# A change to a kernel

A Trainium2 kernel in raw Bass. Each change is traced through the code before it is run; then its result is given, and at the end why.

## The inputs

From the reference program:

~~~python
D_MODEL = 1024
BATCH = 1
SEQ = 256
DEPTH = 2
HEAD_DIM = 64
D_MIX = D_MODEL
A_WIDTH = D_MIX // 4
A_GROUPS = A_WIDTH // HEAD_DIM
CHUNK = 128
B_WIDTH = D_MIX // 2
B_HEADS = B_WIDTH // HEAD_DIM
DILATED_PATTERNS = ((128, 1), (512, 4), (2048, 16))
C_WIDTH = D_MIX - A_WIDTH - B_WIDTH
C_HEADS = C_WIDTH // HEAD_DIM
RET_CHUNK = 128
ROPE_BASE = 10000.0
IN_COLS = 2 * A_WIDTH + 3 * B_WIDTH + 4 * C_WIDTH
N_GROUPS = 4
EXPERTS_PER_GROUP = 4
N_EXPERTS = N_GROUPS * EXPERTS_PER_GROUP
TOP_K_INNER = 2
EXPERT_HIDDEN = D_MODEL // 2
EPS = 1e-6
kernel_name = 'hybrid_gmlp_dilated_retention_hmoe'
_drawn_inputs = setup_inputs
def setup_inputs(seed: int = 0) -> dict:
    key = jax.random.key(seed)
    ks = jax.random.split(key, 20)
    L, D = DEPTH, D_MODEL
    def nrm(k, shape, scale):
        return scale * jax.random.normal(k, shape, jnp.float32)
    return {
        'x': nrm(ks[0], (BATCH, SEQ, D), 1.0),
        'norm1': 1.0 + nrm(ks[1], (L, D), 0.05),
        'w_in': nrm(ks[2], (L, D, IN_COLS), D ** -0.5),
        'a_ln_g': 1.0 + nrm(ks[3], (L, A_WIDTH), 0.05),
        'a_ln_b': nrm(ks[4], (L, A_WIDTH), 0.02),
        'a_ws': nrm(ks[5], (L, A_GROUPS, CHUNK, CHUNK), CHUNK ** -0.5),
        'a_bs': 1.0 + nrm(ks[6], (L, A_GROUPS, CHUNK), 0.1),
        'ret_gn': 1.0 + nrm(ks[7], (L, C_WIDTH), 0.05),
        'w_out': nrm(ks[8], (L, D_MIX, D), D_MIX ** -0.5),
        'norm2': 1.0 + nrm(ks[9], (L, D), 0.05),
        'router_g': nrm(ks[10], (L, D, N_GROUPS), D ** -0.5),
        'router_gb': nrm(ks[11], (L, N_GROUPS), 0.01),
        'router_e': nrm(ks[12], (L, D, N_EXPERTS), D ** -0.5),
        'router_eb': nrm(ks[13], (L, N_EXPERTS), 0.01),
        'w_gate': nrm(ks[14], (L, N_EXPERTS, D, EXPERT_HIDDEN), D ** -0.5),
        'w_up': nrm(ks[15], (L, N_EXPERTS, D, EXPERT_HIDDEN), D ** -0.5),
        'w_down': nrm(ks[16], (L, N_EXPERTS, EXPERT_HIDDEN, D), EXPERT_HIDDEN ** -0.5),
        'final_norm': 1.0 + nrm(ks[17], (D,), 0.05),
    }
def setup_inputs(seed=0):
    import zlib
    import numpy as np
    out = dict(_drawn_inputs(seed))
    spreads = {}
    factors = {'a_ln_b': 4.402, 'router_gb': 2.902}
    for name, (base, spread) in spreads.items():
        noise = np.random.default_rng([zlib.crc32(name.encode()), seed]).standard_normal(out[name].shape)
        drawn = base * np.exp(spread * noise) if base else spread * noise
        out[name] = jnp.asarray(drawn.astype(out[name].dtype))
    for name, factor in factors.items():
        out[name] = (out[name] * factor).astype(out[name].dtype)
    return out
~~~

## The kernel

This version passes the check below. Parts that the changes do not touch are left out, as marked.

~~~python
import numpy as np
import concourse.bass as bass
from concourse import mybir
from contextlib import ExitStack
F32 = mybir.dt.float32
F32R = mybir.dt.float32r
I32 = mybir.dt.int32
ALU = mybir.AluOpType
ACT = mybir.ActivationFunctionType
AX = mybir.AxisListType
P = 128
D = 1024
SEQ = 256
DEPTH = 2
T = SEQ // P
DC = D // P
HD = 64
# ... lines 18 to 20 left out
A_W, B_W, C_W = D // 4, D // 2, D // 4
# ... lines 22 to 35 left out
CONST_PARTS = [("ident", P), ("ones", P), ("logc", 3 * P), ("decay", 4 * 2 * P), ("cos", SEQ), ("sin", SEQ), ("swap", P),
# ... lines 37 to 43 left out
def constant_table():
# ... lines 45 to 50 left out
    def logc(t, s):
# ... lines 52 to 54 left out
    put("logc", np.concatenate([logc(i, i), logc(i + P, np.arange(SEQ))], 1))
    g = 1.0 - 2.0 ** (-5.0 - np.arange(4))
    dist = np.concatenate([i[None, :] - i[:, None], P + i[None, :] - i[:, None]], 1)
    put("decay", np.where(dist[:, None, :] >= 0, g[None, :, None] ** np.maximum(dist, 0)[:, None, :], 0) * HD ** -0.5)
    half = HD // 2
    inv = np.float32(10000.0) ** (-np.arange(half, dtype=np.float32) / np.float32(half))
    ang = (np.arange(SEQ, dtype=np.float32)[None, :] * inv.astype(np.float32)[i % half, None]).astype(np.float32)
# ... lines 62 to 64 left out
    for m in range(P):
        if m % HD < half:
# ... lines 67 to 77 left out
    def __init__(self, sem, turn, start=0):
        self.sem, self.turn, self.start = sem, turn, start
    def at(self, i, k):
        return i * self.turn + (k + self.start)
# ... lines 82 to 85 left out
def hybrid_trunk(nc, x_in, norm1, w_in, a_ln_g, a_ln_b, a_ws, a_bs, ret_gn, w_out, norm2, router_g, router_gb,
                 router_e, router_eb, w_gate, w_up, w_down, final_norm, table, out):
    ctx = ExitStack()
    with ctx:
# ... lines 90 to 102 left out
        hT_parts = [over(f"hT_part{k}", [P, DC, SEQ], gate_a_at + 4 * k * DC * SEQ) for k in range(2)]
        piece_hi = [over("piece_hi0", [P, DC, COLS], gate_a_at + 4 * 2 * DC * SEQ)]
# ... lines 105 to 116 left out
        hT = sb("hT", [P, DC, SEQ])
        sb("xT_rest", [P, DC, GROUP_SLOTS - SEQ])
# ... lines 119 to 124 left out
        at = 0
        def shared(cols):
            nonlocal at
            at += cols
            return gate_b[:, at - cols:at]
        qkb = shared(8 * SEQ).rearrange("p (c t) -> p c t", c=8)
        vb = shared(T * B_W).rearrange("p (t n) -> p t n", t=T)
        qkc = shared(4 * SEQ).rearrange("p (c t) -> p c t", c=4)
        rot = shared(4 * SEQ).rearrange("p (c t) -> p c t", c=4)
        probsT = shared(2 * 12 * P)
        hT_first = probsT[:, 0:DC * SEQ].rearrange("p (c t) -> p c t", c=DC)
        probsT = probsT.rearrange("p (k b j t) -> p k b j t", k=2, b=3, j=4)
        scores = sb("scores", [P, 4, 3 * P])
# ... lines 138 to 144 left out
        mix_a = [over("mix_a_hi", [P, 2, SEQ], nc.sbuf_base - 4 * 4 * P)]
        sgate = sb("sgate", [P, T, C_W])
        wsT = sb("wsT", [P, 4, P])
        mix_a.append(over("mix_a_lo", [P, 2, SEQ], nc.sbuf_base - 4 * 4 * P))
# ... lines 149 to 161 left out
        q_scale = sb("q_scale", [P, T])
# ... lines 163 to 180 left out
        more = sb("more", [P, 3])
# ... lines 182 to 190 left out
        heT = scores.rearrange("p j s -> p (j s)")[:, 0:HID].rearrange("p (c s) -> p c s", c=HC)
        mixedT = [scores.rearrange("p j s -> p (j s)")[:, 0:D].rearrange("p (c t) -> p c t", c=DC), work0.rearrange("p (c t) -> p c t", c=DC)]
        psum = ctx.enter_context(nc.psum_tensor("psum", [P, 8, 512], F32))
# ... lines 194 to 207 left out
        turned = signal("turned", 10)
        turn_copied_a, turn_copied_d = signal("turn_copied_a", 6), signal("turn_copied_d", 6)
# ... lines 210 to 212 left out
        proj_copied_a, proj_copied_d = signal("proj_copied_a", 6), signal("proj_copied_d", 4)
# ... lines 214 to 223 left out
        spatial_done, gated_a = signal("spatial_done", 1), signal("gated_a", 1)
        out_done = signal("out_done", 2 * T)
        x_hi_ready, x_lo_ready = signal("x_hi_ready", 2 * T), signal("x_lo_ready", 2 * T)
        routed, second_routed, route_args, route_exps = signal("routed", 1), signal("second_routed", 1), signal("route_args", 1), signal("route_exps", 1)
        assigned, items_ready = signal("assigned", T), signal("items_ready", 1)
        first_ranked, ranked = signal("first_ranked", 1), signal("ranked", 1)
        range_zeroed, last_zeroed = signal("range_zeroed", 1), signal("last_zeroed", 1)
        settled = signal("settled", 0)
        picked, ranks_cut = signal("picked", 2 * T), signal("ranks_cut", 1)
        gathered, xT_ready, xT_ready_d = signal("gathered", 2 * DC), signal("xT_ready", 2 * DC), signal("xT_ready_d", DC)
        pick_turned, pickT_ready = signal("pick_turned", 1, 1), signal("pickT_ready", 1)
        scales_ready = signal("scales_ready", 1)
        gate_loaded = [[signal(f"gate_loaded{o}{b}", 32) for b in range(2)] for o in range(2)]
        up_loaded = [signal(f"up_loaded{b}", 16) for b in range(2)]
        down_loaded = [signal(f"down_loaded{b}", 32) for b in range(2)]
        gated, upped, gate_tanh = signal("gated", 2, 8), signal("upped", 2, 8), signal("gate_tanh", 1)
        gate_open = signal("gate_open", 1)
        he_ready, he_turned, heT_ready = signal("he_ready", 1), signal("he_turned", 1), signal("heT_ready", 1)
        downed, y_summed = signal("downed", 2, 8), signal("y_summed", 1)
        y_hi_ready, y_lo_ready = signal("y_hi_ready", 2), signal("y_lo_ready", 2, 2)
        scattered, x_added = signal("scattered", 4), signal("x_added", 4, 3)
        VSTEPS = 130
        v_step = signal("v_step", VSTEPS)
        v_last = signal("v_last", 0)
        gained, last_rstd = signal("gained", 1), signal("last_rstd", 1)
        out_ready, out_stored = [signal(f"out_ready{t}", 2) for t in range(T)], [signal(f"out_stored{t}", 32) for t in range(T)]
        final_loaded = signal("final_loaded", 16)
        w_in_p = w_in.rearrange("l (p c) n -> l p c n", c=DC)
        w_out_p = w_out.rearrange("l (c p) n -> l p c n", c=DC)
        gate_d = w_gate.rearrange("l (q e) (p c) n -> (l q) p e c n", e=2, c=DC)
        up_d = w_up.rearrange("l (q e) (p c) n -> (l q) p e c n", e=2, c=DC)
        down_d = w_down.rearrange("l (q e) (p c) n -> (l q) p e c n", e=2, c=HC)
        BQ, BK, ZA, CQK, CVG, BV = range(6)
        PIECE_BANK = (0, 4, 0, 2, 0, 0)
        PIECE_AFTER = {ZA: BQ + 1, CQK: BK + 1, CVG: ZA + 1, BV: CVG + 1}
        PIECE_COL = {BQ: 2 * A_W, BK: 2 * A_W + B_W, CQK: 2 * A_W + 3 * B_W, ZA: 0, BV: 2 * A_W + 2 * B_W,
                     CVG: 2 * A_W + 3 * B_W + 2 * C_W}
        SPLIT = {BK: 0, ZA: 1, CQK: 2, CVG: 3, BV: 4, 6: 5, 7: 6}
        HI_BUFFER = {BK: 1, ZA: 0, CQK: 1, CVG: 0, BV: 1, 6: 0, 7: 1}
        HI_AFTER = {CQK: BK + 1, CVG: ZA + 1, BV: CQK + 1, 6: CVG + 1, 7: BV + 1}
# ... lines 264 to 269 left out
        def half_slots(b):
            return slice(b * HALF_SLOTS, (b + 1) * HALF_SLOTS)
# ... lines 272 to 288 left out
        def _(sp):
            sp.dma_start(x[:], x_in.rearrange("b (t p) d -> p (b t) d", p=P)).then_inc(x_loaded.sem, 16)
            sp.wait_ge(range_zeroed.sem, 1)
            for l in range(DEPTH):
                first = 0 if l == 0 else sp.value_load(items[0:1, 1:2], min_val=0, max_val=4 * PAIRS * DEPTH)
                def load_piece(j, src):
# ... lines 295 to 301 left out
                    if j == BQ:
                        for b in range(2):
                            half = slice(None), slice(4 * b, 4 * b + 4), slice(None)
# ... lines 305 to 307 left out
                def load_halves(dst, src, loaded, used, g, q, back=0, halves=(0, 1), experts=(0, 1)):
                    for b in halves:
# ... lines 310 to 316 left out
                        if dst is down_w:
                            part = slice(2 * b, 2 * b + 2), slice(None)
                        else:
                            part = slice(4 * b, 4 * b + 4), slice(None)
# ... lines 321 to 344 left out
                def pair(g):
                    return sp.snap((g & (PAIRS - 1)) + l * PAIRS)
                def load_gate(g, o):
                    load_halves(gate_w[o], gate_d, gate_loaded[o], gated, g, pair(g), 2)
                def load_up(g):
                    load_halves(up_w, up_d, up_loaded, upped, g, pair(g), 1)
                def load_down(g):
                    load_halves(down_w, down_d, down_loaded, downed, g, pair(g), 1)
# ... lines 353 to 373 left out
        def _(pool):
            def load_mix_params(l):
                row = lambda a: a[bass.ds(l, 1), :]
# ... lines 377 to 380 left out
                for dst, src in [
                        (bs[:], a_bs[bass.ds(l, 1)].rearrange("l g t -> (l t) g")),
                        (ln_g[:], row(a_ln_g).to_broadcast([P, A_W])),
                        (ln_b[:], row(a_ln_b).to_broadcast([P, A_W])),
                        (gn_g[:], row(ret_gn).to_broadcast([P, C_W]))]:
                    pool.dma_start(dst, src).then_inc(mix_params_loaded.sem, 16)
            load_mix_params(0)
            for l in range(DEPTH):
                pool.wait_ge(summed.sem, summed.at(l, 1))
                row = lambda a: a[bass.ds(l, 1), :]
                for dst, src in [
# ... lines 392 to 394 left out
                        (rb[:, 0:GROUPS], row(router_gb).to_broadcast([P, GROUPS])),
                        (rb[:, GROUPS:ROUTE], row(router_eb).to_broadcast([P, EXPERTS]))]:
                    pool.dma_start(dst, src).then_inc(route_params_loaded.sem, 16)
                pool.wait_ge(route_params_loaded.sem, route_params_loaded.at(l, route_params_loaded.turn))
                pool.tensor_tensor(rw[:], rw[:], gain2[:].unsqueeze(2).to_broadcast([P, DC, ROUTE]), ALU.mult).then_inc(rw_scaled.sem, 1)
# ... lines 400 to 404 left out
            pool.dma_start(C("decay"), final_norm.rearrange("(a n) -> a n", a=1).to_broadcast([P, D])).then_inc(final_loaded.sem, 16)
        @block.scalar
        def _(act):
# ... lines 408 to 412 left out
            for l in range(DEPTH):
                first = 0 if l == 0 else act.value_load(items[0:1, 1:2], min_val=0, max_val=4 * PAIRS * DEPTH)
                def copy_turned(t, b):
                    act.wait_ge(turned.sem, turned.at(l, 7 + 2 * t + b))
# ... lines 417 to 428 left out
                def copy_tokens_of(j, k):
                    act.wait_ge(projected.sem, projected.at(l, j + 1))
                    for t in range(T):
                        ins = act.activation(vb[:, t, :], psum[:, PIECE_BANK[j] + t, :], ACT.Copy, scale=rstd_in[:, t:t + 1])
                    ins.then_inc(tokens_copied.sem, 1)
                def exps(k, heads=range(4)):
                    act.wait_ge(masked.sem, masked.at(l, k + 1))
                    for j in heads:
                        act.activation(scores[:, j, 0:P], scores[:, j, 0:P], ACT.Exp, bias=nmax[:, k, j:j + 1],
                                       accum_out=denom[:, k, j:j + 1])
                        ins = act.activation(scores[:, j, P:3 * P], scores[:, j, P:3 * P], ACT.Exp,
# ... lines 440 to 442 left out
                def copy_probs(k):
                    act.wait_ge(probs_turned.sem, probs_turned.at(l, k + 1))
                    for b in (range(3) if k == 0 else (0, 2)):
                        ins = act.activation(probsT[:, k, b].rearrange("p j t -> p (j t)"), psum[:, 4 + b, :], ACT.Copy)
                    ins.then_inc(probs_copied_a.sem, 1)
                act.wait_ge(gain1_loaded.sem, gain1_loaded.at(l, 16))
                for b in range(2):
                    act.wait_ge(turned.sem, turned.at(l, b + 1))
# ... lines 451 to 458 left out
                act.wait_ge(turn_copied_d.sem, turn_copied_d.at(l, 2))
# ... lines 460 to 463 left out
                act.activation(qkb[:, 0:2, :], psum[:, 0:2, 0:SEQ], ACT.Copy).then_inc(proj_copied_a.sem, 1)
                split_hi(ZA)
                act.wait_ge(rstd_in_ready.sem, rstd_in_ready.at(l, 1))
                copy_tokens_of(BK, 0)
                split_hi(CQK)
                copy_piece(ZA, za[:, 0, :], rstd_in[:, 0:1])
                act.wait_ge(proj_copied_d.sem, proj_copied_d.at(l, ZA + 1))
                act.wait_ge(proj_copied_a.sem, proj_copied_a.at(l, ZA))
                act.activation(work0[:], za.rearrange("p t n -> p (t n)"), ACT.Square).then_inc(gelu_squared.sem, 1)
                act.wait_ge(gelu_arg.sem, gelu_arg.at(l, 1))
                act.activation(work1[:], work0[:], ACT.Tanh, scale=GELU_CUBE * float(np.sqrt(2.0 / np.pi))).then_inc(gelu_tanh.sem, 1)
                exps(0)
                split_hi(CVG)
                copy_tokens_of(CQK, 1)
                copy_probs(0)
                act.wait_ge(tokens_turned.sem, tokens_turned.at(l, 2))
                act.activation(qkc.rearrange("p c t -> p (c t)"), psum[:, PIECE_BANK[CQK]:PIECE_BANK[CQK] + 2, :].rearrange("p b n -> p (b n)"),
                               ACT.Copy).then_inc(proj_copied_a.sem, 1)
                split_hi(BV)
                def mixed_hi(dst, bank):
                    act.activation(dst, psum[:, bank, :].rearrange("p (c t) -> p c t", c=2), ACT.Copy).then_inc(hT_hi_ready.sem, 1)
                act.wait_ge(turned.sem, turned.at(l, 5))
                mixed_hi(mix_a[0][:], 7)
                exps(1, (0, 1))
                copy_piece(CVG, vgc[:, 0, :], rstd_in[:, 0:1])
                exps(1, (2, 3))
                act.wait_ge(proj_copied_d.sem, proj_copied_d.at(l, CVG))
                act.wait_ge(proj_copied_a.sem, proj_copied_a.at(l, CVG))
                act.activation(work2.rearrange("p (t n) -> p t n", t=T), vgc[:, :, C_W:2 * C_W], ACT.Tanh, scale=0.5).then_inc(silu_tanh.sem, 1)
                split_hi(6)
                copy_probs(1)
                copy_piece(BV, vb[:, 0, :], rstd_in[:, 0:1])
                act.activation(vb[:, 1, :], psum[:, PIECE_BANK[BV] + 1, :], ACT.Copy, scale=rstd_in[:, 1:2]).then_inc(proj_copied_a.sem, 1)
                split_hi(7, (0,))
                for b in range(2):
                    act.wait_ge(attended.sem, attended.at(l, b + 1))
                    mixed_hi(hT_parts[0][:, 2 + 2 * b:4 + 2 * b, :], 4 + b)
                act.wait_ge(turned.sem, turned.at(l, 6))
                mixed_hi(hT_parts[0][:, 6:8, :], 6)
                split_hi(7, (1,))
                def round_mixed(t, n):
                    half = slice(n * COLS, (n + 1) * COLS)
                    act.activation(x_hi[:, t, :, n * SLOTS:(n + 1) * SLOTS], x[:, t, half].rearrange("p (q c) -> p c q", c=DC),
                                   ACT.Copy).then_inc(x_hi_ready.sem, 1)
                for t in range(T):
                    for n in range(2):
                        half = slice(n * COLS, (n + 1) * COLS)
# ... lines 511 to 521 left out
                def copy_pick(g0, i):
                    act.wait_ge(pick_turned.sem, pick_turned.item(g0, i, 1))
                    act.activation(slot_scales[:, i % 2, :], psum[:, 5, 0:2], ACT.Copy)
                    act.activation(pickT[:, i % 2].rearrange("p t n -> p (t n)"), psum[:, 4, 0:SEQ], ACT.Copy).then_inc(pickT_ready.sem, 1)
# ... lines 526 to 554 left out
            for n in range(2):
                for t in range(T):
                    half = slice(n * COLS, (n + 1) * COLS)
# ... lines 558 to 562 left out
            for n in range(2):
                half = slice(n * COLS, (n + 1) * COLS)
                act.activation(h[:, 0, half], work1[:, half], ACT.Copy, scale=rstd[:, 0:1]).then_inc(out_ready[0].sem, 1)
        @block.tensor
        def _(pe):
# ... lines 568 to 574 left out
            for l in range(DEPTH):
                prev = 0 if l == 0 else pe.value_load(items[0:1, 1:2], min_val=0, max_val=4 * PAIRS * DEPTH)
                def turn(src, t, bank):
                    for b in range(2):
                        for c in range(4 * b, 4 * b + 4):
                            ins = pe.transpose(psum[:, bank + b, (c % 4) * P:(c % 4 + 1) * P], src[:, t, c::DC], ident)
                        ins.then_inc(turned.sem, 1)
                def three_products(j, o, t, wait=False, between=None, chunks=range(DC)):
                    w = piece_hi[HI_BUFFER[j]], piece_lo[j]
                    parts = ((0, 0), (1, 0), (0, 1))
                    for c in chunks:
# ... lines 586 to 589 left out
                        for n, (a, b) in enumerate(parts):
                            src = mix_a if j > BV and c < 2 else hT_parts
# ... lines 592 to 594 left out
                def project(j, between=None):
# ... lines 596 to 601 left out
                    if j == BQ:
                        for c in range(DC):
                            if c % 4 == 0:
                                pe.wait_ge(turn_copied_a.sem, turn_copied_a.at(l, c // 4 + 1))
                                pe.wait_ge(turn_copied_d.sem, turn_copied_d.at(l, c // 4 + 1))
                                pe.wait_ge(bq_loaded[c // 4].sem, bq_loaded[c // 4].at(l, 16))
                            for m in range(4):
                                o = psum[:, bank + m, 0:SEQ]
                                ins = pe.matmul(o, w[:, c, m * P:(m + 1) * P], hT_first[:, c, :], start=(c == 0), stop=(c == DC - 1))
                        ins.then_inc(projected.sem, 1)
                    else:
                        pe.wait_ge(hT_split.sem, hT_split.at(l, 1))
                        for t in range(T):
                            if t == 1 and between is not None:
                                between()
                            ins = three_products(j, psum[:, bank + t, :], t, wait=(t == 0))
                        ins.then_inc(projected.sem, 1)
                def turn_tokens(k, bank):
                    pe.wait_ge(tokens_copied.sem, tokens_copied.at(l, k + 1))
                    for m in range(4):
                        for t in range(T):
                            ins = pe.transpose(psum[:, bank + m // 2, (2 * (m % 2) + t) * P:(2 * (m % 2) + t + 1) * P],
                                               vb[:, t, m * P:(m + 1) * P], ident)
                    ins.then_inc(tokens_turned.sem, 1)
                def score(k):
                    pe.wait_ge(proj_copied_a.sem, proj_copied_a.at(l, BQ + 1))
# ... lines 628 to 639 stand in the diff
                    if k == 1:
                        pe.wait_ge(decayed.sem, decayed.at(l, 1))
                    for b in range(3):
                        for j in range(4):
                            ins = pe.transpose(psum[:, 4 + b, j * P:(j + 1) * P], scores[:, j, b * P:(b + 1) * P], ident)
                    ins.then_inc(probs_turned.sem, 1)
                def attend(b):
                    pe.wait_ge(proj_copied_a.sem, proj_copied_a.at(l, BV + 1))
                    pe.wait_ge(probs_copied_a.sem, probs_copied_a.at(l, 2))
                    pe.wait_ge(probs_copied_d.sem, probs_copied_d.at(l, 1))
                    for j in range(2 * b, 2 * b + 2):
                        for tile in range(2):
                            for k in range(2):
# ... lines 653 to 662 stand in the diff
                        for t in range(T):
                            k = 2 * c + t
                            ins = pe.transpose(psum[:, bank, k * P:(k + 1) * P], h[:, t, (first + c) * P:(first + c + 1) * P], ident)
                    ins.then_inc(turned.sem, 1)
                def retain():
                    pe.wait_ge(decayed.sem, decayed.at(l, 1))
                    for j in range(4):
                        v = slice(j * HD, (j + 1) * HD)
                        pe.matmul(psum[:, 2, j * HD:(j + 1) * HD], decay_first[:, j, 0:P], vgc[:, 0, v], start=True, stop=True)
                        o = psum[:, 2, (4 + j) * HD:(5 + j) * HD]
                        pe.matmul(o, decay_first[:, j, P:SEQ], vgc[:, 0, v], start=True, stop=False)
                        ins = pe.matmul(o, decay_last[:, j, :], vgc[:, 1, v], start=False, stop=True)
                    ins.then_inc(retained.sem, 1)
                for t in range(T):
                    pe.wait_ge(x_added.sem, x_added.at(prev, t - 1))
                    turn(x, t, 4 + 2 * t)
# ... lines 679 to 684 left out
                project(BK)
                pe.wait_ge(ws_masked.sem, ws_masked.at(l, 1))
                project(ZA, lambda: turn_tokens(0, 6))
                score(0)
                project(CQK)
                turn_probs(0)
                turn_tokens(1, PIECE_BANK[CQK])
                pe.wait_ge(vn_ready.sem, vn_ready.at(l, 1))
                for g in range(4):
                    ins = pe.matmul(psum[:, 7, :].rearrange("p (t n) -> p t n", t=T)[:, :, g * HD:(g + 1) * HD], wsT[:, g, :],
                                    za[:, :, A_W + g * HD:A_W + (g + 1) * HD], start=True, stop=True)
                ins.then_inc(spatial_done.sem, 1)
                def swap_score():
                    pe.wait_ge(proj_copied_a.sem, proj_copied_a.at(l, CQK))
                    for n in range(2):
                        ins = pe.matmul(psum[:, 2 + n, :], C("swap"), qkc[:, 2 * n:2 * n + 2, :].rearrange("p c t -> p (c t)"),
                                        start=True, stop=True)
                    ins.then_inc(swapped.sem, 1)
                    score(1)
                    pe.wait_ge(gated_a.sem, gated_a.at(l, 1))
                    turn_mix(0, 7)
                project(CVG, swap_score)
                pe.wait_ge(rotated.sem, rotated.at(l, 1))
                pe.wait_ge(masked.sem, masked.at(l, 2))
                pe.wait_ge(turn_copied_d.sem, turn_copied_d.at(l, 3))
                for c in range(2):
                    for tile in range(2):
                        for j in range(2):
                            rows = slice(HD * j, HD * (j + 1))
                            q, kk = rot[rows, c, :], rot[rows, 2 + c, :]
                            bank = (2, 3, 6, 7)[2 * c + j]
                            ins = pe.matmul(psum[:, bank, 0:SEQ] if tile == 0 else psum[:, bank, SEQ:SEQ + P],
                                            kk[:, tile * P:(tile + 1) * P], q[:, tile * P:], start=True, stop=True)
                ins.then_inc(inner_ready.sem, 1)
                def probs_retain():
                    retain()
                    turn_probs(1)
                project(BV, probs_retain)
                def turn_mixed(t):
                    pe.wait_ge(x_mixed.sem, x_mixed.at(l, 2 * t + 2))
                    turn(x, t, MIXED_BANK[t])
                def route(t):
                    pe.wait_ge(turn_copied_a.sem, turn_copied_a.at(l, 4 + 2 * t))
                    for c in range(DC):
                        ins = pe.matmul(psum[:, t, 0:ROUTE], mixedT[t][:, c, :], rw[:, c, :],
                                        start=(c == 0), stop=(c == DC - 1))
                    return ins
                for t in range(T):
                    three_products(6, psum[:, OUT_BANK[0][t], :], t, wait=(t == 0), chunks=(0, 1))
                    attend(t)
                pe.wait_ge(gated_c.sem, gated_c.at(l, 1))
                turn_mix(6, 6)
                def out_part(n, t, chunks, wait=False):
                    return three_products(6 + n, psum[:, OUT_BANK[n][t], :], t, wait=wait, chunks=chunks)
                pe.wait_ge(turn_copied_d.sem, turn_copied_d.at(l, 4))
                out_part(0, 0, (2, 3), wait=True)
                pe.wait_ge(turn_copied_d.sem, turn_copied_d.at(l, 5))
                out_part(0, 0, (4, 5), wait=True)
                out_part(0, 1, (2, 3))
                pe.wait_ge(turn_copied_d.sem, turn_copied_d.at(l, 6))
# ... lines 745 to 754 left out
                pe.matmul(psum[:, 0, 32:32 + EXPERTS], C("before"), asg[:, 0, :], start=True, stop=True).then_inc(first_ranked.sem, 1)
# ... lines 756 to 764 left out
                def gather_first(g0):
                    experts = slice(0, GROUP)
                    pe.wait_ge(x_added.sem, x_added.item(g0, 0, 0))
                    pe.wait_ge(picked.sem, picked.group(g0, l, 1))
                    for bank in range(4, 8):
                        pe.matmul(psum[:, bank, :], pick[:, 0, 0:2].rearrange("p e s -> p (e s)"), zero[:].to_broadcast([P, 512]), start=True, stop=False)
# ... lines 771 to 792 left out
                def gather(g0, q, b):
                    experts = slice(b * GROUP, (b + 1) * GROUP)
# ... lines 795 to 893 left out
        def _(dve):
            V = nc.vector
            def inverse_roots(m, link, first=0):
                part = slice(None), slice(first, m)
                link(V.tensor_scalar(guess_bits[part], meansq[part].bitcast(I32), -0.5, ROOT_MAGIC, ALU.mult, ALU.add))
                y0 = guess_bits[part].bitcast(F32)
                for n in range(3):
                    link(V.scalar_tensor_tensor(newton[part], y0, -0.5, meansq[part], ALU.mult, ALU.mult))
                    link(V.tensor_tensor(newton[part], newton[part], y0, ALU.mult))
                    ins = V.scalar_tensor_tensor(rstd[part], newton[part], 1.5, y0, ALU.add, ALU.mult)
# ... lines 904 to 915 left out
            def square():
                V.tensor_tensor_reduce(out=h[:, 1, :], in0=x[:, 1, :], in1=x[:, 1, :], scale=1.0, scalar=0.0,
                                       op0=ALU.mult, op1=ALU.add, accum_out=sumsq[:, 1:2]).then_inc(summed.sem, 1)
# ... lines 919 to 921 left out
            for l in range(DEPTH):
                step = [0]
                def link(ins):
                    step[0] += 1
                    ins.then_inc(v_step.sem, 1)
                    dve.wait_ge(v_step.sem, v_step.at(l, step[0]))
                def split_lo(j, b):
                    part = slice(None), slice(4 * b, 4 * b + 4)
                    dve.wait_ge(piece_hi_ready.sem, piece_hi_ready.at(l, 2 * SPLIT[j] + b + 1))
                    V.tensor_tensor(piece_lo[j][part], piece[j][part], piece_hi[HI_BUFFER[j]][part].bitcast(F32),
                                    ALU.subtract).then_inc(piece_split.sem, 1)
                def copy_piece(j, dst, scale=None):
                    dve.wait_ge(projected.sem, projected.at(l, j + 1))
                    if scale is None:
                        ins = V.tensor_copy(dst, psum[:, PIECE_BANK[j] + 1, :])
                    else:
                        ins = V.tensor_scalar(dst, psum[:, PIECE_BANK[j] + 1, :], scale, None, ALU.mult)
                    ins.then_inc(proj_copied_d.sem, 1)
                def mask(k):
                    dve.wait_ge(scored.sem, scored.at(l, k + 1))
# ... lines 942 to 952 stand in the diff
                def copy_probs(k):
                    dve.wait_ge(probs_turned.sem, probs_turned.at(l, k + 1))
                    V.tensor_copy(probsT[:, k, 1].rearrange("p j t -> p (j t)"), psum[:, 5, :]).then_inc(probs_copied_d.sem, 1)
                def norm_probs(k):
                    dve.wait_ge(exped.sem, exped.at(l, k + 1))
                    link(V.reciprocal(rdenom[:, k, :], denom[:, k, :]))
                    for part, sums in ((slice(0, P), slice(0, 4)), (slice(P, 3 * P), slice(4, 8))):
                        v = scores[:, :, part]
                        ins = V.tensor_tensor(v, v, rdenom[:, k, sums].unsqueeze(2).to_broadcast([P, 4, part.stop - part.start]), ALU.mult)
                    ins.then_inc(normed.sem, 1)
                def mixed_lo(hi, lo, bank, count):
                    dve.wait_ge(hT_hi_ready.sem, hT_hi_ready.at(l, count))
                    V.tensor_tensor(lo, psum[:, bank, :].rearrange("p (c t) -> p c t", c=2), hi.bitcast(F32),
                                    ALU.subtract).then_inc(turn_copied_d.sem, 1)
                def pick_part(q, t, half):
                    first = GROUP * half
                    experts = slice(2 * GROUP * q + first, 2 * GROUP * q + first + GROUP)
                    V.tensor_tensor(pick[:, t, first:first + GROUP], C("slot").unsqueeze(1).to_broadcast([P, GROUP, SLOTS]),
                                    r["rank"][:, t, experts].unsqueeze(2).to_broadcast([P, GROUP, SLOTS]), ALU.is_equal).then_inc(picked.sem, 1)
# ... lines 972 to 976 left out
                def split_x(t, n):
                    part = slice(None), t, slice(None), slice(n * SLOTS, (n + 1) * SLOTS)
# ... lines 979 to 981 left out
                def cut_ranks(g0, q):
                    rk = r["rank"][:, :, 2 * GROUP * q:2 * GROUP * (q + 1)]
                    dve.wait_ge(picked.sem, picked.group(g0, q + l, 2 * T))
                    V.tensor_scalar(rk, rk, -float(SLOTS), None, ALU.add).then_inc(ranks_cut.sem, 1)
                    dve.wait_ge(ranks_cut.sem, ranks_cut.group(g0, q + l, 1))
                dve.wait_ge(gain1_loaded.sem, gain1_loaded.at(l, 16))
                for b in range(2):
                    dve.wait_ge(turned.sem, turned.at(l, 3 + b))
                    V.tensor_tensor(hT_first[:, 4 * b:4 * b + 4, P:SEQ], psum[:, 6 + b, :].rearrange("p (c t) -> p c t", c=4),
                                    gain1[:, 4 * b:4 * b + 4].unsqueeze(2).to_broadcast([P, 4, P]), ALU.mult).then_inc(turn_copied_d.sem, 1)
# ... lines 992 to 994 left out
                link(V.tensor_scalar(meansq[:, 0:T], sumsq[:], 1.0 / D, EPS, ALU.mult, ALU.add))
                link(inverse_roots(T, link))
                link(V.tensor_copy(rstd_in[:], rstd[:, 0:T]))
                V.tensor_scalar(q_scale[:], rstd[:, 0:T], HD ** -0.5, None, ALU.mult).then_inc(rstd_in_ready.sem, 1)
# ... lines 999 to 1003 left out
                V.tensor_copy(qkb[:, 2:4, :], psum[:, 2:4, 0:SEQ]).then_inc(proj_copied_d.sem, 1)
                dve.wait_ge(const_loaded.sem, 16)
                dve.wait_ge(ws_turned.sem, ws_turned.at(l, 1))
                V.tensor_tensor(wsT[:], psum[:, 7, :].rearrange("p (g t) -> p g t", g=4),
                                C("causal").unsqueeze(1).to_broadcast([P, 4, P]), ALU.mult).then_inc(ws_masked.sem, 1)
# ... lines 1009 to 1012 left out
                V.tensor_copy(qkb[:, 4:8, :].rearrange("p c t -> p (c t)"), psum[:, 6:8, :].rearrange("p b n -> p (b n)")).then_inc(proj_copied_d.sem, 1)
# ... lines 1014 to 1017 left out
                V.scalar_tensor_tensor(work0[:], work0[:], 1.0 / GELU_CUBE, zf, ALU.add, ALU.mult).then_inc(gelu_arg.sem, 1)
                mask(0)
                dve.wait_ge(gelu_tanh.sem, gelu_tanh.at(l, 1))
                link(V.scalar_tensor_tensor(zf, work1[:], 1.0, zf, ALU.add, ALU.mult))
# ... lines 1022 to 1026 left out
                link(V.tensor_scalar(meansq[:, 0:T], moments[:, :, 1], 4 * EPS, None, ALU.add))
# ... lines 1028 to 1033 left out
                for t in range(T):
                    v = za[:, t, A_W:2 * A_W]
                    ins = V.scalar_tensor_tensor(v, v, rstd[:, t:t + 1], ln_b[:], ALU.mult, ALU.add)
                ins.then_inc(vn_ready.sem, 1)
                split_lo(CVG, 0)
                split_lo(CVG, 1)
                dve.wait_ge(spatial_done.sem, spatial_done.at(l, 1))
                w0 = work0[:, 0:T * A_W].rearrange("p (t g d) -> p t g d", t=T, g=4)
                for t in range(T):
                    link(V.tensor_tensor(w0[:, t], psum[:, 7, t * A_W:(t + 1) * A_W].rearrange("p (g d) -> p g d", g=4),
                                         bs[:].unsqueeze(2).to_broadcast([P, 4, HD]), ALU.add))
                V.scalar_tensor_tensor(h[:, :, 0:A_W], work0[:, 0:T * A_W].rearrange("p (t n) -> p t n", t=T), 0.5, za[:, :, 0:A_W],
                                       ALU.mult, ALU.mult).then_inc(gated_a.sem, 1)
                dve.wait_ge(proj_copied_a.sem, proj_copied_a.at(l, CQK))
                V.tensor_tensor(rot[:], qkc[:], C("cos").unsqueeze(1).to_broadcast([P, 4, SEQ]), ALU.mult).then_inc(cos_done.sem, 1)
                split_lo(BV, 0)
                partner = work1.rearrange("p (c t) -> p c t", c=4)
                dve.wait_ge(swapped.sem, swapped.at(l, 1))
                V.tensor_tensor(partner, psum[:, 2:4, :].rearrange("p b (c t) -> p (b c) t", c=2),
                                C("sin").unsqueeze(1).to_broadcast([P, 4, SEQ]), ALU.mult).then_inc(swap_read.sem, 1)
                dve.wait_ge(swap_read.sem, swap_read.at(l, 1))
                dve.wait_ge(cos_done.sem, cos_done.at(l, 1))
                V.tensor_tensor(rot[:], rot[:], partner, ALU.add).then_inc(rotated.sem, 1)
                mask(1)
                mixed_lo(mix_a[0][:], mix_a[1][:], 7, 2)
                copy_piece(CVG, vgc[:, 1, :], rstd_in[:, 1:2])
                split_lo(BV, 1)
                norm_probs(1)
                dve.wait_ge(inner_ready.sem, inner_ready.at(l, 1))
                dec = C("decay").rearrange("p (j t) -> p j t", j=4)
                for j, bank in ((0, 2), (2, 6)):
                    link(V.tensor_tensor(decay_first[:, j:j + 2, :], psum[:, bank:bank + 2, 0:SEQ], dec[:, j:j + 2, :], ALU.mult))
                    ins = V.tensor_tensor(decay_last[:, j:j + 2, :], psum[:, bank:bank + 2, SEQ:SEQ + P],
                                          dec[:, j:j + 2, 0:P], ALU.mult)
                    if j == 0:
                        link(ins)
                ins.then_inc(decayed.sem, 1)
                split_lo(6, 0)
                copy_probs(1)
                dve.wait_ge(silu_tanh.sem, silu_tanh.at(l, 1))
                link(V.scalar_tensor_tensor(sgate[:], work2.rearrange("p (t n) -> p t n", t=T), 1.0, vgc[:, :, C_W:2 * C_W], ALU.add, ALU.mult))
                link(V.tensor_tensor(sgate[:], sgate[:], gn_g[:].unsqueeze(1).to_broadcast([P, T, C_W]), ALU.mult))
                dve.wait_ge(retained.sem, retained.at(l, 1))
                o = psum[:, 2, :].rearrange("p (k d) -> p k d", d=HD)
                cen = work1[:, 0:512].rearrange("p (k d) -> p k d", d=HD)
                sq = work1[:, 512:1024].rearrange("p (k d) -> p k d", d=HD)
                link(V.tensor_reduce(gsum[:], o, AX.X, ALU.add))
                link(V.scalar_tensor_tensor(cen, gsum[:].unsqueeze(2).to_broadcast([P, 8, HD]), -1.0 / HD, o, ALU.mult, ALU.add))
                link(V.tensor_tensor(sq, cen, cen, ALU.mult))
                link(V.tensor_reduce(gsum[:], sq, AX.X, ALU.add))
                link(V.tensor_scalar(meansq[:], gsum[:], 1.0 / HD, EPS, ALU.mult, ALU.add))
                link(inverse_roots(8, link))
                link(V.tensor_tensor(cen, cen, rstd[:].unsqueeze(2).to_broadcast([P, 8, HD]), ALU.mult))
                V.scalar_tensor_tensor(h[:, :, A_W + B_W:D], work1[:, 0:512].rearrange("p (t n) -> p t n", t=T), 0.5, sgate[:],
                                       ALU.mult, ALU.mult).then_inc(gated_c.sem, 1)
                split_lo(6, 1)
                for b in range(2):
                    part = slice(None), slice(2 + 2 * b, 4 + 2 * b)
                    mixed_lo(hT_parts[0][part], hT_parts[1][part], 4 + b, 3 + b)
                part = slice(None), slice(6, 8)
                mixed_lo(hT_parts[0][part], hT_parts[1][part], 6, 5)
                split_lo(7, 0)
                split_lo(7, 1)
                def add_mixed(t, n):
                    dve.wait_ge(out_done.sem, out_done.at(l, 2 * t + n + 1))
                    xs = x[:, t, n * COLS:(n + 1) * COLS]
                    V.tensor_tensor(xs, psum[:, OUT_BANK[n][t], :], xs, ALU.add).then_inc(x_mixed.sem, 1)
                def first_mean(t):
                    dve.wait_ge(squared.sem, squared.at(l, 2 + 2 * t))
                    link(V.tensor_scalar(mean_half[:, t:t + 1], half_sums[:, t, 0:1], 1.0 / D, EPS, ALU.mult, ALU.add))
                def tile_root(t):
                    dve.wait_ge(squared.sem, squared.at(l, 3 + 2 * t))
                    link(V.scalar_tensor_tensor(meansq[:, t:t + 1], half_sums[:, t, 1:2], 1.0 / D, mean_half[:, t:t + 1], ALU.mult, ALU.add))
                    link(inverse_roots(t + 1, link, t))
                def choose(t):
# ... lines 1109 to 1114 left out
                    link(V.scalar_tensor_tensor(R["logit"], psum[:, t, 0:ROUTE], rstd[:, t:t + 1], rb[:], ALU.mult, ALU.add))
# ... lines 1116 to 1119 left out
                    link(V.tensor_tensor(R["sel"].rearrange("p (g e) -> p g e", g=GROUPS), experts.rearrange("p (g e) -> p g e", g=GROUPS),
                                         R["gpen"].unsqueeze(2).to_broadcast([P, GROUPS, PER_GROUP]), ALU.add))
                    for m, eq, pr, oh, sel in (("m1", "eq1", "p1", "oh1", "sel"), ("m2", "eq2", "p2", "oh2", "sel2")):
                        if sel == "sel2":
                            link(V.scalar_tensor_tensor(R["sel2"], R["oh1"], 3 * NEG, R["sel"], ALU.mult, ALU.add))
# ... lines 1125 to 1128 left out
                    V.tensor_tensor(R["assign"], R["oh1"], R["oh2"], ALU.add).then_inc(assigned.sem, 1)
# ... lines 1130 to 1134 left out
                def tile_rank(t):
                    link(V.scalar_tensor_tensor(r["rank"][:, t, :], psum[:, 0, 32 + EXPERTS * t:32 + EXPERTS * (t + 1)], 1.0, r["assign"][:, t, :],
                                                ALU.add, ALU.mult))
# ... lines 1138 to 1161 left out
                def combine_weights():
                    dve.wait_ge(route_exps.sem, route_exps.at(l, 1))
                    V.tensor_scalar(R["e1"], R["e"], 1.0, None, ALU.add)
                    link(V.tensor_reduce(R["gsum"], R["gexp"], AX.X, ALU.add))
# ... lines 1166 to 1168 left out
                    V.tensor_tensor(R["cw"], R["oh1"], r["w1"][:].to_broadcast([P, T, EXPERTS]), ALU.mult)
                    link(V.tensor_tensor(R["w2"], R["w1"], R["e"], ALU.mult))
                    V.tensor_scalar(token_scales[:, :, :, 0], rstd[:, 0:T].unsqueeze(2).to_broadcast([P, T, EXPERTS]), 0.5, None, ALU.mult)
                    link(V.scalar_tensor_tensor(rstd_sq[:], rstd[:, 0:T], 0.5, rstd[:, 0:T], ALU.mult, ALU.mult))
                    link(V.tensor_tensor(R["t1"], R["oh2"], r["w2"][:].to_broadcast([P, T, EXPERTS]), ALU.mult))
                    link(V.tensor_tensor(R["cw"], R["cw"], R["t1"], ALU.add))
                    V.tensor_tensor(token_scales[:, :, :, 1], R["cw"], rstd_sq[:].unsqueeze(2).to_broadcast([P, T, EXPERTS]),
                                    ALU.mult).then_inc(scales_ready.sem, 1)
                def count_items():
# ... lines 1178 to 1183 left out
                    link(V.tensor_reduce(more_sum[:], more[:], AX.X, ALU.add))
                    link(V.scalar_tensor_tensor(last_f[:], last_f[:], float(PAIRS), more_sum[:], ALU.add, ALU.add))
                    V.tensor_copy(items[:, 1:2], last_f[:]).then_inc(items_ready.sem, 1)
                def add_items(g0, i):
                    for n in range(2):
                        for t in range(T):
# ... lines 1190 to 1192 left out
                            V.tensor_tensor(xs, psum[:, added_bank(i, n, t), :], xs, ALU.add).then_inc(x_added.sem, 1)
                def item(g0, i):
                    dve.wait_ge(gate_tanh.sem, gate_tanh.item(g0, i, 1))
                    V.scalar_tensor_tensor(sig, sig, 1.0, psum[:, 0, :], ALU.add, ALU.mult).then_inc(gate_open.sem, 1)
# ... lines 1197 to 1213 left out
                    for n in range(2):
                        dve.wait_ge(y_hi_ready.sem, y_hi_ready.item(g0, i, n + 1))
                        ys = slice(n * COLS, (n + 1) * COLS)
# ... lines 1217 to 1221 left out
                assert step[0] == VSTEPS, ("VSTEPS", step[0])
# ... lines 1223 to 1231 left out
            def link(ins):
                step[0] += 1
                ins.then_inc(v_last.sem, 1)
                dve.wait_ge(v_last.sem, step[0])
# ... lines 1236 to 1238 left out
            link(V.tensor_scalar(mean_half[:], half_sums[:, :, 0], 1.0 / D, EPS, ALU.mult, ALU.add))
            dve.wait_ge(squared.sem, squared.at(DEPTH, 2 * T))
            link(V.scalar_tensor_tensor(meansq[:, 0:T], half_sums[:, :, 1], 1.0 / D, mean_half[:], ALU.mult, ALU.add))
            inverse_roots(T, link).then_inc(last_rstd.sem, 1)
            dve.wait_ge(last_rstd.sem, 1)
            for n in range(2):
                half = slice(n * COLS, (n + 1) * COLS)
# ... lines 1246 to 1249 left out
def kernel(**inputs):
# ... lines 1251 to 1260 left out
    args.append(nc.dram_tensor("out", (1, SEQ, D), F32, kind="ExternalOutput").ap())
    hybrid_trunk(nc, *args)
    return run(nc, [arrays], core_ids=[0]).results[0]["out"]
~~~

## The check

Each version is built for the chip and then run in the instruction-level simulator with its race detector on. The run must end, and the outputs must be finite and agree with the reference within bounds. A version can fail by a data race, a semaphore race, a deadlock, NaN or inf, wrong values, a read of memory that it has not written, or a refusal by the build. The simulator fills memory that was never written with NaN and refuses most reads of bytes that still belong to an earlier tile.

## Change 1, to the kernel above

~~~diff
--- before.py
+++ after.py
@@ -628,12 +628,16 @@
                     pe.wait_ge(proj_copied_d.sem, proj_copied_d.at(l, BK + 1))
                     if k == 1:
                         pe.wait_ge(probs_copied_a.sem, probs_copied_a.at(l, 1))
-                    rows = slice(HD * k, HD * (k + 1))
-                    for j in range(4):
-                        q, kk = qkb[rows, j, :], qkb[rows, 4 + j, :]
-                        pe.matmul(psum[:, 4, j * P:(j + 1) * P], q[:, 0:P], kk[:, 0:P], start=True, stop=True)
-                        ins = pe.matmul(psum[:, 5 + j // 2, (j % 2) * SEQ:(j % 2 + 1) * SEQ], q[:, P:SEQ], kk,
-                                        start=True, stop=True)
+                    for s0, s1 in ((True, False), (False, False), (True, True), (False, True)):
+                        for row in range(2):
+                            rows = slice(HD * row, HD * (row + 1))
+                            pair = int(s1)
+                            q, kk = qkb[rows, 2 * k + pair, :], qkb[rows, 4 + 2 * k + pair, :]
+                            if s0 == (row == 0):
+                                head = 2 * row + pair
+                                ins = pe.matmul(psum[:, 6, head * P:(head + 1) * P], q[:, 0:P], kk[:, 0:P], start=True, stop=True)
+                            else:
+                                ins = pe.matmul(psum[:, 4 + row, pair * SEQ:(pair + 1) * SEQ], q[:, P:SEQ], kk, start=True, stop=True)
                     ins.then_inc(scored.sem, 1)
                 def turn_probs(k):
                     pe.wait_ge(normed.sem, normed.at(l, k + 1))
@@ -653,10 +657,10 @@
                                 cols = slice((2 * j + k) * HD, (2 * j + k + 1) * HD)
                                 o = psum[k * HD:(k + 1) * HD, 4 + j // 2, (j % 2) * SEQ:(j % 2 + 1) * SEQ]
                                 if tile == 0:
-                                    pe.matmul(o.rearrange("p (b t) -> p b t", b=2), vb[:, 0, cols], probsT[:, k, 0:2, j, :],
+                                    pe.matmul(o.rearrange("p (b t) -> p b t", b=2), vb[:, 0, cols], probsT[:, b, 0:2, 2 * k + j % 2, :],
                                               start=True, stop=False)
                                 else:
-                                    ins = pe.matmul(o[:, P:SEQ], vb[:, 1, cols], probsT[:, k, 2, j, :], start=False, stop=True)
+                                    ins = pe.matmul(o[:, P:SEQ], vb[:, 1, cols], probsT[:, b, 2, 2 * k + j % 2, :], start=False, stop=True)
                     ins.then_inc(attended.sem, 1)
                 def turn_mix(first, bank):
                     for c in range(2):
@@ -942,11 +946,11 @@
                     logc = C("logc")
                     if k == 1:
                         dve.wait_ge(probs_turned.sem, probs_turned.at(l, 1))
-                    link(V.scalar_tensor_tensor(scores[:, :, 0:P], psum[:, 4, :].rearrange("p (j s) -> p j s", j=4), q_scale[:, 0:1],
+                    link(V.scalar_tensor_tensor(scores[:, :, 0:P], psum[:, 6, :].rearrange("p (j s) -> p j s", j=4), q_scale[:, 0:1],
                                                 logc[:, 0:P].unsqueeze(1).to_broadcast([P, 4, P]), ALU.mult, ALU.add))
                     for b in range(2):
                         link(V.scalar_tensor_tensor(scores[:, 2 * b:2 * b + 2, P:3 * P],
-                                                    psum[:, 5 + b, :].rearrange("p (j s) -> p j s", j=2), q_scale[:, 1:2],
+                                                    psum[:, 4 + b, :].rearrange("p (j s) -> p j s", j=2), q_scale[:, 1:2],
                                                     logc[:, P:3 * P].unsqueeze(1).to_broadcast([P, 2, SEQ]), ALU.mult, ALU.add))
                     link(V.tensor_reduce(nmax[:, k, 0:4], scores[:, :, 0:P], AX.X, ALU.max, negate=True))
                     V.tensor_reduce(nmax[:, k, 4:8], scores[:, :, P:3 * P], AX.X, ALU.max, negate=True).then_inc(masked.sem, 1)
~~~

### Trace

1. The diff, hunk by hunk.
 - Hunk 1 (`score`): heads are regrouped. `score(k)` now takes chunks 2k and 2k+1 of `qkb` in both 64-row halves. First-tile scores go to bank 6 at column block `head`, and second-tile scores go to bank `4 + row`. `scored` is still incremented once, by the last `ins`.
 - Hunk 2 (`attend`): the `probsT` index changes from `[:, k, ..., j]` to `[:, b, ..., 2 * k + j % 2]`, at two places.
 - Hunk 3 (`mask`): first-tile scores are read from bank 6 instead of 4, and second-tile scores from `4 + b` instead of `5 + b`.

2. Hunk 1, loop by hand with k = 0. `s0 == (row == 0)` selects the bank-6 branch.
 - (True, False): m1 is row 0, head 0, bank 6, columns 0:128. m2 is row 1, bank 5, columns 0:256.
 - (False, False): m3 is row 0, bank 4, columns 0:256. m4 is row 1, head 2, bank 6, columns 256:384.
 - (True, True): m5 is row 0, head 1, bank 6, columns 128:256. m6 is row 1, bank 5, columns 256:512.
 - (False, True): m7 is row 0, bank 4, columns 256:512. m8 is row 1, head 3, bank 6, columns 384:512.

 Every (row, pair) gets one first tile and one second tile, so the 12 blocks of 128 columns fill banks 4, 5 and 6 exactly once. For k = 1 only the chunks change, to 2, 3 and 6, 7; both lie inside the eight chunks of `qkb`.

3. Are the head indices consistent across the hunks? The bank-6 block is 2*row + pair, and `mask` reads it as `scores[:, j, 0:P]` with j = 2*row + pair. Bank 4 + row, half `pair`, becomes `scores[:, 2 * b:2 * b + 2]` with b = row, which is the same index. `turn_probs` keeps j, and `copy_probs` keeps it in `probsT[:, k, b, j]`. In `attend(b)`, j runs over 2b and 2b+1. The head in `cols` is `2 * j + k`, meaning chunk j, half k. That chunk was scored in call j // 2 = b with pair j % 2 and row k, so `probsT[:, b, ..., 2 * k + j % 2]` is right. For j = 3, k = 1 it is call 1, index 3, and `cols` is head 7. The values agree.

4. Does `score(0)` overwrite banks still being read? Bank 6 held transposed tokens from `turn_tokens(0, 6)`. `V.tensor_copy(qkb[:, 4:8, :]...)` reads banks 6 and 7 and increments `proj_copied_d`. `score` has `pe.wait_ge(proj_copied_d.sem, proj_copied_d.at(l, BK + 1))`, value 2 within the layer; the printed increments before it are the `qkb[:, 2:4, :]` copy and then this one. Banks 4 and 5 held the BK projection, read by `copy_tokens_of(BK, 0)`. `turn_tokens` waited on `tokens_copied` earlier in the same PE queue. The same waits cover the `qkb` operands, with `proj_copied_a` for chunks 0 and 1. This closes.

5. Does `score(1)` come too early for banks 4 to 6? They hold transposed probabilities of call 0. ACT copies all three banks when k == 0 (`range(3) if k == 0`), then increments `probs_copied_a`, and the context line under `if k == 1` waits for it. The later `inner_ready` loop writes banks 6 and 7 only after `masked.at(l, 2)`, and `mask(1)` has read bank 6 by then. Ordered.

6. Operand legality: `q` and `kk` start at partition 0 or 64 together, K = 64, the output is 128 partitions, and N is 128 or 256, inside one bank. Each block uses start=True and stop=True in disjoint columns, so clearing the written bits loses no partial sum. Legal.

7. Which row tiles run together? Formerly one call of `score` used only `rows = slice(HD * k, HD * (k + 1))`, a single row tile. Now rows 0:64 and 64:128 alternate. The Trainium skill's TensorE page says matmuls in distinct row groups run concurrently. Its PSUM page warns that different row tiles may not access the same bank at the same time, that software must synchronise them, and that two such writes into one bank and quadrant raise a collision or give silently wrong sums. The columns being disjoint does not help, since the clash is by bank and quadrant.

8. Does the loop keep bank 6 to one row tile at a time? Row 0 writes it in m1 and m5, and row 1 in m4 and m8. Inside each (row 0, row 1) pair the banks differ: 6/5, 4/6, 6/5, 4/6. Across the pair boundary they do not: m4 is row 1 into bank 6, and m5, the very next matmul, is row 0 into bank 6. Both outputs cover all 128 partitions, so all four quadrants are shared.

9. What orders m4 against m5? No semaphore is incremented before the closing `ins.then_inc(scored.sem, 1)`, and no `pe.wait_ge` stands inside the loops. No full-array matmul lies between them either. m5 uses other rows than m4, so it need not queue behind it in the array. By column counts row 0 is busy 128 + 256 = 384 columns before m5, and row 1 needs 256 + 128 = 384 columns to finish m4. The hand-over is a dead heat with nothing enforcing it. Start and end in program order does not exclude overlap: that is exactly how row tiles overlap. The m1/m4 pair and the m5/m8 pair are further apart, but also have no wait between them.

10. Contrast with the rotated scores: `bank = (2, 3, 6, 7)[2 * c + j]` with row half j gives row 0 banks 2 and 6, and row 1 banks 3 and 7. No bank there is shared between row tiles. In `score` each half needs 512 + 256 = 768 columns, one and a half banks, so three banks cannot be divided without sharing.

11. Does `scored`, raised only by m8, cover m7 of the other row tile? The TensorE page states that concurrent matmuls complete in program order, so one increment on the last is sound. The mask reads are then safe.

12. `attend`: K = 128, so it is not row tiled. Its waits `probs_copied_a.at(l, 2)` and `probs_copied_d.at(l, 1)` cover both halves of `probsT`, so the new first index is written. `v_step` count is unchanged, since `mask` links the same instructions.

13. Weighing: indices, values, waits and legality all hold. The one fault is bank 6 written from both row tiles back to back (m4 then m5) without a wait, met first at `score(0)` of layer 0. The forecast is a PSUM bank conflict reported as a data race. The remaining doubt is whether the detector treats the PE queue, or the paired timing, as enough order between the row tiles.

Verdict before the run: it fails with a data race (chance of passing: 27 in 100).

### Result

The version failed with a data race.

~~~text
PsumBankConflict: PSUM bank conflict (core 0): PE WRITE(psum) and the earlier PE WRITE(psum) both use PSUM bank 6, partitions 0-31, and nothing orders them: the earlier instruction is PE instruction #157 and engine PE is only synchronized with PE instructions through #132. PSUM collision: two Tensor Engine matmuls from different row tiles (stationary operands at SBUF partitions 0 and 64, tiling mode 64x128) write the same PSUM bank quadrant (partitions 0-127 and 0-127) without ordering. The PE array runs different row tiles of one tiling mode concurrently; on trn2 this is NRT error 1004 (PSUM_COLLISION) at 4 or more fp32 columns per matmul and silently wrong sums at 1-2 columns.
Prior Instruction I-1632 :  PE Matmult wait:S[proj_copied_d]>=2 out=[dt.float32@psum_set+3072:[[4096, 128], [1, 128]]] in=[dt.float32@gate_b_set+1024:[[8192, 64], [1, 128]], dt.float32@gate_b_set:[[8192, 64], [1, 128]]] start_tensor_calc=True stop_tensor_calc=True tile_size=(64, 128) tile_position=(0, 0) 
Current Instruction I-1635 :  PE Matmult out=[dt.float32@psum_set+3328:[[4096, 128], [1, 128]]] in=[dt.float32@gate_b_set+525312:[[8192, 64], [1, 128]], dt.float32@gate_b_set+524288:[[8192, 64], [1, 128]]] start_tensor_calc=True stop_tensor_calc=True tile_size=(64, 128) tile_position=(64, 0) 
~~~

## Trying a fix

Steps 8 and 9 found the fault. The message catches its first pair: m1 (I-1632, offset 3072, stationary partition 0) against m4 (I-1635, offset 3328, partition 64), both in bank 6. One ordered hand-over from row 0 to row 1 per call is needed; grouping the bank-6 writes permits it.

~~~diff
--- before.py
+++ after.py
@@ -223,4 +223,5 @@
         vn_ready, silu_tanh = signal("vn_ready", 1), signal("silu_tanh", 1)
         spatial_done, gated_a = signal("spatial_done", 1), signal("gated_a", 1)
+        low_rows_scored = signal("low_rows_scored", 2)
         out_done = signal("out_done", 2 * T)
         x_hi_ready, x_lo_ready = signal("x_hi_ready", 2 * T), signal("x_lo_ready", 2 * T)
@@ -629,5 +630,5 @@
                     if k == 1:
                         pe.wait_ge(probs_copied_a.sem, probs_copied_a.at(l, 1))
-                    for s0, s1 in ((True, False), (False, False), (True, True), (False, True)):
+                    for s0, s1 in ((True, False), (True, True), (False, False), (False, True)):
                         for row in range(2):
                             rows = slice(HD * row, HD * (row + 1))
@@ -636,5 +637,9 @@
                             if s0 == (row == 0):
                                 head = 2 * row + pair
+                                if head == 2:
+                                    pe.wait_ge(low_rows_scored.sem, low_rows_scored.at(l, k + 1))
                                 ins = pe.matmul(psum[:, 6, head * P:(head + 1) * P], q[:, 0:P], kk[:, 0:P], start=True, stop=True)
+                                if head == 1:
+                                    ins.then_inc(low_rows_scored.sem, 1)
                             else:
                                 ins = pe.matmul(psum[:, 4 + row, pair * SEQ:(pair + 1) * SEQ], q[:, P:SEQ], kk, start=True, stop=True)
~~~

Heads 0 and 1 now fill bank 6 from row 0 first, and head 2 waits for head 1 to complete, so both earlier writes are ordered before row 1 enters. Banks 4 and 5 each keep one row tile. The count is two increments per layer, one per call, each issued before its wait. The risks are one more semaphore, and a second fault behind the first; both look small. Chance of passing: 88 in 100.

The patched version passed the check.

The run bears out the hand-over: with head 2 waiting for head 1, both row tiles may use bank 6, though the patched version was not run on a chip. The patch cures the fault and keeps the regrouped heads. It gives up the overlap of row 1's bank-6 matmuls with row 0's. "One ordered hand-over from row 0 to row 1 per call is needed" holds only while the tiles share bank 6; a separate bank for each row tile's first-tile scores would also do, but by step 10's count that takes a fourth bank.

## Why change 1 failed

The rule is on the Trainium skill's PSUM page: different row tiles of one tiling mode may not write one bank and quadrant unsynchronised, and PSUM is to be guarded by bank and quadrant, not by address. Before the change each call used only `rows = slice(HD * k, HD * (k + 1))`, and the wait on `probs_copied_a` separated the calls.

A chip can be harmed where two such writes overlap: the page measured error 1004 at four or more columns, and these have 128.

The trace in hindsight. Steps 7 to 9 decided it. The cause is right, but the first pair is not. Step 13 says "(m4 then m5) without a wait, met first at `score(0)`"; the check stopped at m1 and m4, a pair that step 9 had noted as lacking a wait too.

The recounts hold: banks 6/5, 4/6, 6/5, 4/6; 384 columns on each side; 768 columns per half; the wait value 2.

Step 13's doubt whether queue order or timing would satisfy the detector is settled: neither did. The patched version passed, so no second fault was hidden from the check. Step 4's count of `proj_copied_d` leans on left-out lines, since one of its four increments per layer is not printed. Actual overlap on a chip: not run.

To carry over. When matmuls from two row tiles (here, stationary operands at partitions 0 and 64) can be in flight together, list the PSUM banks and quadrants each tile writes over all trips. Any bank and quadrant written by both in one tiling mode needs a wait or an explicit drain at each change of tile, or separate banks or quadrants for the tiles, even where the columns are disjoint.
